# A change to a kernel

A Trainium2 kernel in Tile for eight cores. Each change is traced through the code before it is run; then its result is given, and at the end why.

## The inputs

From the reference program:

~~~python
D_MODEL = 1024
BATCH = 1
SEQ = 128
DEPTH = 1
DEC_BATCH = 1
DEC_SEQ = 512
PAST_LEN = 128
GRID_W = 64
N_DIFF_HEADS = 4
DIFF_HEAD_DIM = 64
ATT_WIDTH = N_DIFF_HEADS * 2 * DIFF_HEAD_DIM
N_FOURIER_GROUPS = 4
FOURIER_GROUP_DIM = 128
FOURIER_WIDTH = N_FOURIER_GROUPS * FOURIER_GROUP_DIM
MIX_WIDTH = ATT_WIDTH + FOURIER_WIDTH
IN_WIDTH = 3 * ATT_WIDTH + FOURIER_WIDTH
ROPE_BASE = 10000.0
Q_BLOCK = 128
N_PEER_HEADS = 8
PEER_KEY_DIM = 256
N_KEYS = 128
N_EXPERTS = N_KEYS * N_KEYS
PEER_TOPK = 16
TOKEN_BLOCK = 128
EPS = 1e-6
kernel_name = "hybrid_diffattn_fnet_peer_dit_step"
_drawn_inputs = setup_float32
def setup_float32(seed: int = 0) -> dict:
    key = jax.random.key(0)
    ks = jax.random.split(key, 24)
    f32 = jnp.float32
    nrm = lambda k, shp, sc: jax.random.normal(k, shp, f32) * sc
    D = D_MODEL
    cshape = (DEC_BATCH, DEPTH, PAST_LEN, N_DIFF_HEADS, 2 * DIFF_HEAD_DIM)
    return {
        "x_prompt": nrm(ks[0], (BATCH, SEQ, D), 1.0),
        "x_sample": nrm(ks[1], (DEC_BATCH, DEC_SEQ, D), 1.0),
        "cache_k": nrm(ks[2], cshape, 1.0),
        "cache_v": nrm(ks[3], cshape, 1.0),
        "c": nrm(ks[4], (DEC_BATCH, D), 1.0),
        "c_ctx": nrm(ks[5], (D,), 1.0),
        "w_mod": nrm(ks[6], (DEPTH, D, 6 * D), D ** -0.5),
        "b_mod": nrm(ks[7], (DEPTH, 6 * D), 0.01),
        "norm1_g": 1.0 + nrm(ks[8], (DEPTH, D), 0.05),
        "w_in": nrm(ks[9], (DEPTH, D, IN_WIDTH), D ** -0.5),
        "lam_q1": nrm(ks[10], (DEPTH, DIFF_HEAD_DIM), 0.1),
        "lam_k1": nrm(ks[11], (DEPTH, DIFF_HEAD_DIM), 0.1),
        "lam_q2": nrm(ks[12], (DEPTH, DIFF_HEAD_DIM), 0.1),
        "lam_k2": nrm(ks[13], (DEPTH, DIFF_HEAD_DIM), 0.1),
        "subln_g": 1.0 + nrm(ks[14], (DEPTH, 2 * DIFF_HEAD_DIM), 0.05),
        "w_fourier": nrm(ks[15], (DEPTH, N_FOURIER_GROUPS, FOURIER_GROUP_DIM, FOURIER_GROUP_DIM), FOURIER_GROUP_DIM ** -0.5),
        "w_out": nrm(ks[16], (DEPTH, MIX_WIDTH, D), MIX_WIDTH ** -0.5),
        "norm2_g": 1.0 + nrm(ks[17], (DEPTH, D), 0.05),
        "w_query": nrm(ks[18], (DEPTH, D, N_PEER_HEADS * PEER_KEY_DIM), D ** -0.5),
        "sub_keys": nrm(ks[19], (DEPTH, N_PEER_HEADS, 2, N_KEYS, PEER_KEY_DIM // 2), (PEER_KEY_DIM // 2) ** -0.5),
        "expert_u": nrm(ks[20], (DEPTH, N_EXPERTS, D), D ** -0.5),
        "expert_v": nrm(ks[21], (DEPTH, N_EXPERTS, D), 0.5),
        "final_g": 1.0 + nrm(ks[22], (D,), 0.05),
    }
def setup_float32(seed=0):
    import zlib
    import numpy as np
    out = dict(_drawn_inputs(seed))
    spreads = {}
    factors = {'lam_q1': 5.712}
    for name, (base, spread) in spreads.items():
        noise = np.random.default_rng([zlib.crc32(name.encode()), seed]).standard_normal(out[name].shape)
        drawn = base * np.exp(spread * noise) if base else spread * noise
        out[name] = __import__('jax').numpy.asarray(drawn.astype(out[name].dtype))
    for name, factor in factors.items():
        out[name] = (out[name] * factor).astype(out[name].dtype)
    return out
def setup_inputs():
    return {k: jnp.asarray(v).astype(jnp.bfloat16) for k, v in setup_float32(0).items()}
~~~

## The kernel

This version passes the check below. Parts that the changes do not touch are left out, as marked.

~~~python
import numpy as np
import concourse.bass as bass
from concourse import mybir
from concourse.kernels.custom_comms.mesh import tile_mesh_einops_device
BF = mybir.dt.bfloat16
F32 = mybir.dt.float32
I32 = mybir.dt.int32
U16 = mybir.dt.uint16
A = mybir.AluOpType
ACT = mybir.ActivationFunctionType
AX = mybir.AxisListType
ALL = [list(range(8))]
EPS = 1e-6
LAM_INIT = 0.2
CORE8 = ("core_a", "core_b", "hbm")
CORE4 = ("core_a", "core_b")
def input_shard_spec():
    return {
        "w_mod": (None, None, CORE8),
        "b_mod": (None, CORE8),
# ... lines 21 to 26 stand in the diff
def _bf(a):
    import ml_dtypes
    return np.ascontiguousarray(np.asarray(a, np.float64).astype(np.float32).astype(ml_dtypes.bfloat16))
def _tables():
    nf = 16
    inv = 10000.0 ** (-np.arange(nf) / nf)
    tok = np.arange(512)
    ar = (tok // 64)[:, None] * inv
    ac = (tok % 64)[:, None] * inv
    ang = np.concatenate([ar, ar, ac, ac], axis=-1)
# ... lines 37 to 58 left out
def kernel(tc, ins, outs):
# ... lines 60 to 65 left out
    d_ones = nc.inline_tensor(ones_np, name="c_ones")
    d_x1 = [nc.dram_tensor(f"x1_rows{i}", [80, 512], F32) for i in range(2)]
    V, S, G, T, SP = nc.vector, nc.scalar, nc.gpsimd, nc.tensor, nc.sync
    ET = mybir.EngineType
    def act(out, in_, func, **k):
        return S.activation(out, in_, func, **k)
    def gate(dma, after):
        tc.add_manual_dep(dma.ins, after.ins.name, mybir.DependencyInfo(mybir.DependencyClass.Sync, mybir.DependencyReason.DATA), reason="order loads behind an exchange")
    import contextlib
    es = contextlib.ExitStack()
    with es:
        pers = es.enter_context(tc.sbuf_pool(name="pers", bufs=1))
        psA = es.enter_context(tc.psum_pool(name="psA", bufs=2))
        psB = es.enter_context(tc.psum_pool(name="psB", bufs=4))
        es.enter_context(tc.manual_schedule(engines={ET.PE, ET.Activation, ET.DVE, ET.SP}))
        def big(name):
            return psA.tile([128, 2, 512], F32, name=name, tag="big")
        def small(shape, dt, name):
# ... lines 84 to 96 stand in the diff
        ones4 = pers.tile([64, 64], F32, name="ones4")
        x1 = pers.tile([80, 1024], F32, name="x1")
# ... lines 99 to 107 stand in the diff
            V.tensor_scalar(tmp, ss, 1.0 / n, EPS, op0=A.mult, op1=A.add)
            G.tensor_tensor(out, tmp, nhalf[0:out.shape[0], :], op=A.pow)
        with tc.sbuf_pool(name="front", bufs=1) as fr, tc.sbuf_pool(name="fr2", bufs=2) as fr2:
            f0cm = tc.sbuf_pool(name="f0", bufs=1)
            f0 = f0cm.__enter__()
            cc = f0.tile([128, 2, 8], BF, name="cc")
            wm = f0.tile([128, 8, 768], BF, name="wm")
            wmv = ins["w_mod"][0].rearrange("(p j) c -> p j c", j=8)
            def load_wm(q):
                SP.dma_start(out=wm[:, :, 256 * q:256 * q + 256], in_=wmv[:, :, 256 * q:256 * q + 256])
            load_wm(0)
            S.dma_start(out=cc[:, 0, :], in_=ins["c_ctx"][:].rearrange("(p j) -> p j", j=8))
            S.dma_start(out=cc[:, 1, :], in_=ins["c"][0].rearrange("(p j) -> p j", j=8))
# ... lines 121 to 126 left out
            S.dma_start(out=cst[:], in_=d_const[:, :])
# ... lines 128 to 132 left out
            G.dma_start(out=vecb[:], in_=ins["b_mod"][0].rearrange("(a p) -> a p", p=128))
            G.dma_start(out=vec[0:8, :], in_=ins["norm1_g"][0].rearrange("(a p) -> a p", p=128))
            G.dma_start(out=vec[8:16, :], in_=ins["norm2_g"][0].rearrange("(a p) -> a p", p=128))
            G.dma_start(out=vec[16:17, :], in_=ins["subln_g"][:, :])
            G.dma_start(out=vec[17:25, :], in_=ins["final_g"][:].rearrange("(a p) -> a p", p=128))
            lq = fr.tile([1, 4, 64], BF, name="lq")
            for i, n in enumerate(("lam_q1", "lam_k1", "lam_q2", "lam_k2")):
                G.dma_start(out=lq[:, i, :], in_=ins[n][0:1, :])
            one1 = fr.tile([1, 128], F32, name="one1")
            V.memset(one1[:], 1.0)
            xt = f0.tile([128, 5, 1024], BF, name="xt")
            xs = ins["x_sample"][0]
            xp = ins["x_prompt"][0]
            xsm = xs[bass.ds(sh * 256, 256), :].rearrange("(a p) d -> p a d", p=128)
            xso = xs[bass.ds(oh * 256, 256), :].rearrange("(a p) d -> p a d", p=128)
            SP.dma_start(out=xt[:, 0, :], in_=xsm[:, 0])
            SP.dma_start(out=xt[:, 1, :], in_=xsm[:, 1])
            SP.dma_start(out=xt[0:64, 4, :], in_=xp[bass.ds(sh * 64, 64), :])
            SP.dma_start(out=xt[64:128, 4, :], in_=xp[bass.ds(oh * 64, 64), :])
            SP.dma_start(out=xt[:, 2, :], in_=xso[:, 0])
            SP.dma_start(out=xt[:, 3, :], in_=xso[:, 1])
            wi = fr.tile([128, 8, 4, 128], BF, name="wi")
            wiv = ins["w_in"][0].rearrange("(a p) (f h c) -> p a f h c", p=128, f=4, h=4)
            wi_dma = []
            for f in (1, 0, 2, 3):
                wi_dma.append(SP.dma_start(out=wi[:, :, f, :], in_=wiv[:, :, f, bass.ds(hh, 1), :].rearrange("p a h c -> p a (h c)")))
            rp = fr.tile([128, 2, 512], BF, name="rp")
            rpv = d_rope[:, :, :].rearrange("k p t -> p k t")
            SP.dma_start(out=rp[:, :, 0:256], in_=rpv[:, :, bass.ds(sh * 256, 256)])
            SP.dma_start(out=rp[:, :, 256:512], in_=rpv[:, :, bass.ds(oh * 256, 256)])
            ck = fr.tile([128, 128], BF, name="ck")
            cv = fr.tile([128, 128], BF, name="cv")
            SP.dma_start(out=ck[:], in_=ins["cache_k"][0, 0, :, 0, :])
            SP.dma_start(out=cv[:], in_=ins["cache_v"][0, 0, :, 0, :])
            wf = fr.tile([128, 128], BF, name="wf")
            SP.dma_start(out=wf[:], in_=ins["w_fourier"][0, 0])
            DT = fr.tile([128, 4, 2, 256], BF, name="DT")
            SP.dma_start(out=DT[:, 0:2], in_=d_dft[bass.ds(sh, 1), bass.ds(sh * 256, 256)].rearrange("o (a p) k t -> p (o a) (k t)", p=128))
            SP.dma_start(out=DT[:, 2:4], in_=d_dft[bass.ds(sh, 1), bass.ds(oh * 256, 256)].rearrange("o (a p) k t -> p (o a) (k t)", p=128))
            DP = fr.tile([128, 2, 64], BF, name="DP")
# ... lines 173 to 186 stand in the diff
            th = f0.tile([128, 2, 8], F32, name="th")
            act(th[:], cc[:], ACT.Tanh, scale=0.5)
            V.tensor_scalar(th[:], th[:], 0.5, 0.5, op0=A.mult, op1=A.add)
            sf = f0.tile([128, 2, 8], F32, name="sf")
            V.tensor_tensor(sf[:], th[:], cc[:], op=A.mult)
            sc = f0.tile([128, 8, 4], BF, name="sc")
            scv = sc[:].rearrange("p j c -> p c j")
            V.tensor_copy(scv[:, 0:2], sf[:])
            V.tensor_tensor(scv[:, 2:4], sf[:], scv[:, 0:2], op=A.subtract)
            xT = fr.tile([128, 8, 768], BF, name="xT")
            ss = fr.tile([128, 5], F32, name="ss")
            rs = fr.tile([128, 5], F32, name="rs")
            rt = fr.tile([128, 5], F32, name="rt")
# ... lines 200 to 207 left out
            def norm_b(t):
                xn = f0.tile([128, 1024], BF, name="xn", bufs=2)
                V.tensor_scalar(xn[:], xt[:, t, :], rs[:, t:t + 1], None, op0=A.mult)
                pt = small([128, 8, 128], BF, "pxt")
                for d in range(8):
                    T.transpose(pt[:, d, :], xn[:, d * 128:(d + 1) * 128], ident)
                XN[t] = pt
            def norm_c(t, eng=None):
                a, b = cols[t]
                (S.copy if eng is S else V.tensor_copy)(xT[:, :, a:b], XN[t][:])
            pvb = small([128, 6], BF, "pvb")
            T.transpose(pvb[:], vecb[:], cst[0:6, 0:6])
            V.tensor_copy(vecT[:, 25:31], pvb[:])
            def warm_pe(n, width=512):
                pwm = big("pwm")
                for _ in range(n):
                    T.matmul(pwm[:, 0, 0:width], ident, cst[:, 0:width], start=True, stop=True)
            warm_pe(2)
            pm = small([128, 6, 4], F32, "pmod")
            for ct in range(6):
                if ct in (2, 4):
                    warm_pe(4 if ct == 2 else 1)
# ... lines 230 to 233 left out
            V.tensor_tensor(mc3, pm[:, :, 0:2], vecT[:, 25:31].unsqueeze(2).broadcast_to([128, 6, 2]), op=A.add)
            mdone = V.tensor_tensor(mc3, pm[:, :, 2:4], mc3, op=A.add)
            tile_mesh_einops_device(tc, modall[:].rearrange("p (r a) c -> p r (a c)", r=8), modc[:], repeat="R p f -> S p R f", replica_groups=ALL)
            gate(wi_dma[0], mdone)
            pv_ = small([128, 25], BF, "pvec")
            T.transpose(pv_[:], vec[:], cst[0:25, 0:25])
            V.tensor_copy(vecT[:, 0:25], pv_[:])
            warm_pe(4)
            A1 = fr.tile([128, 8, 2], F32, name="A1")
            hT = xT
            def modulate(d, lo, hi, c, eng):
                o = hT[:, d, lo:hi]
                if eng is S:
                    act(o, o, ACT.Identity, scale=A1[:, d, c:c + 1], bias=modall[:, d, c:c + 1])
                else:
                    eng.tensor_scalar(o, o, A1[:, d, c:c + 1], modall[:, d, c:c + 1], op0=A.mult, op1=A.add)
            lj = fr.tile([1, 2, 64], F32, name="lj")
            ld = fr.tile([1, 2], F32, name="ld")
# ... lines 252 to 256 left out
            warm_pe(2, 256)
            norm_r(1)
            norm_b(1)
            warm_pe(2, 256)
# ... lines 261 to 263 left out
            warm_pe(2, 256)
            norm_r(2)
            norm_c(1)
            V.tensor_scalar(A1[:], modall[:, 8:16, :], 1.0, None, op0=A.add)
            V.tensor_tensor(A1[:], A1[:], vecT[:, 0:8].unsqueeze(2).broadcast_to([128, 8, 2]), op=A.mult)
# ... lines 269 to 272 left out
            for d in range(8):
                modulate(d, 0, 256, 1, S if d % 2 else V)
                modulate(d, 256, 384, 0, G if d % 2 else (S if d % 4 else V))
            kT = fr.tile([128, 768], BF, name="kT")
            pkA = big("pkA")
            pkB = big("pkB")
            pq = small([128, 320], F32, "pq")
            for d in range(8):
                T.matmul(pkA[:, 0, 0:384], wi[:, d, 1, :], hT[:, d, 0:384], start=(d == 0), stop=(d == 7))
            norm_c(2, S)
# ... lines 283 to 285 left out
            kraw = fr.tile([128, 2, 256], BF, name="kraw")
            qT = fr.tile([128, 320], BF, name="qT")
            qraw = fr.tile([128, 256], BF, name="qraw")
            modulate(0, 384, 640, 1, V)
            modulate(1, 384, 640, 1, S)
# ... lines 291 to 293 left out
            S.copy(kraw[:, 0, :], pkA[:, 0, 0:256])
# ... lines 295 to 298 left out
            S.copy(kT[:, 384:512], pkA[:, 0, 256:384])
            V.tensor_scalar(qT[:, 256:320], pq[:, 256:320], 0.125, None, op0=A.mult)
            vfs = fr.tile([128, 5, 256], BF, name="vfs")
            kvp = fr.tile([64, 256], BF, name="kvp")
            wi3 = wi[:].rearrange("p a f c -> p a (f c)")
            PVF = {}
            def vf(t):
                a, b = cols[t]
                lo = 256 if t < 4 else 128
                pvf = small([128, 512], F32, "pvf")
# ... lines 309 to 311 left out
            def vfc(t):
                S.copy(vfs[:, t, :], PVF[t][:, 256:512])
                if t == 4:
                    S.copy(kvp[:], PVF[t][0:64, 128:384])
            PU = {}
            def utile(a, eng):
                if a not in PU:
                    pu = PU[a] = small([128, 8, 128], BF, "pu")
                    for d in range(8):
                        T.transpose(pu[:, d, :], UN[a][:, d * 128:(d + 1) * 128], ident)
                if eng is None:
                    return
                pu = PU[a]
                return (V.tensor_copy if eng == "v" else S.copy)(UT[:, :, a * 128:a * 128 + 128], pu[:])
            sb = fr.tile([128, 8, 2, 40], BF, name="sb")
# ... lines 327 to 331 left out
            for i in range(3):
                MX[i] = fr.tile([128, 2], F32, name=f"mx{i}")
                ZZ[i] = fr.tile([128, 2], F32, name=f"zz{i}")
                RR[i] = fr.tile([128, 2], F32, name=f"rr{i}")
                SO[i] = fr.tile([128, 1], F32, name=f"so{i}")
                RO[i] = fr.tile([128, 1], F32, name=f"ro{i}")
                TM[i] = fr.tile([128, 1], F32, name=f"tm{i}")
            def scores(i, m):
                r = slice(64 * m, 64 * m + 64)
                if i == 2:
                    p = small([128, 128], F32, "psp")
                    T.matmul(p[0:64, :], qT[r, 256:320], kT[r, 384:512], start=True, stop=True)
                    PS[i, m, "v"] = p[0:64, :]
                else:
                    p = big("ps")
# ... lines 347 to 364 left out
            def sw(i):
                n, k = NQ[i], NK[i]
                V.reciprocal(RR[i][0:n, 1:2], ZZ[i][0:n, 1:2])
                V.tensor_scalar(RR[i][0:n, 0:1], ZZ[i][0:n, 0:1], lam[0:n, :], RR[i][0:n, 1:2], op0=A.mult, op1=A.mult)
                G.tensor_scalar(RR[i][0:n, 1:2], ZZ[i][0:n, 0:1], ZZ[i][0:n, 0:1], EPS, op0=A.mult, op1=A.mult)
                e0, e1 = EE[i, 0][0:n, 0:k], EE[i, 1][0:n, 0:k]
                return V.scalar_tensor_tensor(e1, e1, RR[i][0:n, 0:1], e0, op0=A.mult, op1=A.add)
            def sT(i, eng="s"):
                n, k = NQ[i], NK[i]
                nb = k // 128
                pw = small([128, 5, 128], BF, "pw")
                for b in range(nb):
                    T.transpose(pw[:, b, 0:n], EE[i, 1][0:n, b * 128:(b + 1) * 128], cst[0:n, 0:n])
                wT = fr2.tile([128, 5, 128], BF, name="wT")
                (V.tensor_copy if eng == "v" else S.copy)(wT[:, 0:nb, 0:n], pw[:, 0:nb, 0:n])
                WT[i] = wT
            def spv(i):
                n, nb = NQ[i], NK[i] // 128
                po = small([128, 128], F32, "po")
# ... lines 384 to 389 left out
            def snorm_a(i):
                n = NQ[i]
                V.tensor_scalar(TM[i][0:n, :], SO[i][0:n, :], 1.0 / 128, RR[i][0:n, 1:2], op0=A.mult, op1=A.add)
                G.tensor_tensor(RO[i][0:n, :], TM[i][0:n, :], nhalf[0:n, :], op=A.pow)
            def snorm_b(i):
                n = NQ[i]
                V.tensor_scalar(AN[i][0:n, :], PO[i][0:n, :], RO[i][0:n, :], 1.0 - LAM_INIT, op0=A.mult, op1=A.mult)
            def sout(i):
                n = NQ[i]
                pa = small([128, 128], BF, "pa")
                T.transpose(pa[:, 0:n], AN[i][0:n, :], cst[0:n, 0:n])
                o = sb[:, :, 0, 16 * i:16 * i + 16] if i < 2 else sb[:, :, 0, 32:40]
                return V.tensor_scalar(o, pa[:, 0:n].rearrange("p (r i) -> p r i", r=8), vecT[:, 16:17], None, op0=A.mult)
            PR = {}
            def rope_a(raw, tag):
                pr = PR[tag] = small([128, 256], F32, "prr")
                T.matmul(pr[:], rotm, raw, start=True, stop=True)
            def rope(dst, raw, cs, tag):
# ... lines 408 to 410 left out
                ta = fr.tile([128, 256], BF, name=f"ta{tag}")
                tb = fr.tile([128, 256], BF, name=f"tb{tag}")
                V.tensor_tensor(ta[:], raw, rp[:, 0, cs], op=A.mult)
                V.tensor_tensor(tb[:], pr[:], rp[:, 1, cs], op=A.mult)
                V.tensor_tensor(dst, ta[:], tb[:], op=A.add)
            f0cm.__exit__(None, None, None)
            f1cm = tc.sbuf_pool(name="f1", bufs=1, reuse_waits="tile")
            f1 = f1cm.__enter__()
            wo = f1.tile([128, 8, 1024], BF, name="wo")
            wov = ins["w_out"][0].rearrange("(a p) c -> p a c", p=128)
            for a in range(0, 8, 2):
                SP.dma_start(out=wo[:, a:a + 2, :], in_=wov[:, a:a + 2, :])
            for s_ in range(2):
# ... lines 424 to 429 stand in the diff
            rope(kT[:, 128:384], kraw[:, 0, :], slice(0, 256), 1)
            for d in range(8):
                T.matmul(pkB[:, 1, 0:256], wi[:, d, 1, :], hT[:, d, 384:640], start=(d == 0), stop=(d == 7))
            vf(0)
            S.copy(kraw[:, 1, :], pkB[:, 1, 0:256])
            rope_a(kraw[:, 1, :], 2)
            V.tensor_tensor(lj[:], lqv[:, :, 0, :], lqv[:, :, 1, :], op=A.mult)
            V.tensor_reduce(ld[:], lj[:], axis=AX.X, op=A.add)
            pck = small([128, 128], BF, "pck")
            T.transpose(pck[:], ck[:], ident)
            S.copy(kT[:, 0:128], pck[:])
# ... lines 441 to 452 left out
            V.tensor_scalar(ld[:, 0:1], ld[:, 1:2], ld[:, 0:1], LAM_INIT, op0=A.subtract, op1=A.subtract)
            sexp(0, 0)
            smax(0, 1)
            vf(1)
            pcd = small([128, 256], F32, "pcd")
            T.matmul(pcd[:, 0:128], cdm, wf[:], start=True, stop=True)
# ... lines 459 to 468 stand in the diff
            smax(1, 0)
            sexp(1, 0)
            scores(1, 1)
            smax(1, 1)
            sexp(1, 1)
            sT(2)
# ... lines 475 to 486 left out
            pf = big("pf")
# ... lines 488 to 491 left out
            S.copy(fc[:, 0:512], pf[:, 0, :])
# ... lines 493 to 500 left out
            pfot = big("pfo")
            pfo = pfot[:, 0, 0:320]
            T.matmul(pfo[:, 0:256], cdw[:, 0, :], fc[:, 0:256], start=True, stop=False)
            T.matmul(pfo[:, 0:256], cdw[:, 1, :], fc[:, 256:512], start=False, stop=True)
            T.matmul(pfo[:, 256:320], cdw[:, 0, :], fc[:, 512:576], start=True, stop=False)
            T.matmul(pfo[:, 256:320], cdw[:, 1, :], fc[:, 576:640], start=False, stop=True)
            for b in range(2):
                S.copy(sb[:, :, 1, 16 * b:16 * b + 16], pfo[:, 128 * b:128 * b + 128].rearrange("p (r i) -> p r i", r=8))
            S.copy(sb[:, :, 1, 32:40], pfo[:, 256:320].rearrange("p (r i) -> p r i", r=8))
# ... lines 510 to 521 stand in the diff
            g1row = f1.tile([80, 1024], BF, name="g1row")
            gex = f1.tile([128, 8, 80], BF, name="gex")
            gex2 = pers.tile([128, 2, 3, 2, 16, 2], BF, name="gex2")
            A2 = f1.tile([128, 8, 2], F32, name="A2")
            A2e = f1.tile([128, 8, 80], F32, name="A2e")
            B2e = f1.tile([128, 8, 80], F32, name="B2e")
            def expand(dst, src):
                gate(G.tensor_copy(dst[:, :, 0:64], src[:, :, 1:2].broadcast_to([128, 8, 64])), salast)
                gate(G.tensor_copy(dst[:, :, 64:80], src[:, :, 0:1].broadcast_to([128, 8, 16])), salast)
            expand(gex[:], modall[:, 16:24, :])
            gate(G.tensor_scalar(A2[:], modall[:, 32:40, :], 1.0, None, op0=A.add), salast)
            G.tensor_tensor(A2[:], A2[:], vecT[:, 8:16].unsqueeze(2).broadcast_to([128, 8, 2]), op=A.mult)
            expand(A2e[:], A2[:])
            expand(B2e[:], modall[:, 24:32, :])
            for b in range(2):
# ... lines 537 to 550 stand in the diff
            mvp = mixT[:, :, 64:80].rearrange("p (k h) (s t) -> p k h s t", k=2, s=2)
            for k in range(2):
                mcopy = V.tensor_copy(mvs[:, k], rvv[:, :, :, k, 0:32])
                V.tensor_copy(mvp[:, k], rvv[:, :, :, k, 32:40])
            ss2 = f1.tile([80, 4], F32, name="ss2")
            rs2 = f1.tile([80, 1], F32, name="rs2")
            tm2 = f1.tile([80, 1], F32, name="tm2")
            jk2 = f1.tile([80, 512], BF, name="jk2")
            for k, (lo, hi) in enumerate(((0, 320), (320, 640), (640, 896), (896, 1024))):
                pot = small([128, 512], F32, "po1")
                po = pot[0:80, 0:hi - lo]
                for kt in range(8):
                    T.matmul(po, mixT[:, kt, :], wo[:, kt, lo:hi], start=(kt == 0), stop=(kt == 7))
# ... lines 564 to 576 stand in the diff
            xh = [f1.tile([80, 512], BF, name=f"xh{i}") for i in range(2)]
            ph = [small([128, 4, 80], BF, f"ph{i}") for i in range(2)]
            h2f = [f1.tile([128, 4, 80], F32, name=f"h2f{i}") for i in range(2)]
            V.tensor_scalar(xh[0][:], x1[:, 0:512], rs2[:], None, op0=A.mult)
            V.tensor_scalar(xh[1][:], x1[:, 512:1024], rs2[:], None, op0=A.mult)
            for i in range(2):
                for d in range(4):
# ... lines 584 to 591 stand in the diff
            tile_mesh_einops_device(tc, h2a[1][:].rearrange("p r d t -> p r (d t)"), h2[1][:].rearrange("p d t -> p (d t)"), repeat="R p f -> S p R f", replica_groups=ALL, stream="h1")
            kva = f1.tile([64, 8, 256], BF, name="kva")
            gate(G.tensor_copy(iof[:], iow[:].unsqueeze(2).broadcast_to([128, 128, 16])), h2last)
# ... lines 595 to 603 stand in the diff
            for hf in range(2):
                SP.dma_start(out=d_x1[hf][:, :], in_=x1[:, 512 * hf:512 * hf + 512])
            f1cm.__exit__(None, None, None)
        with tc.sbuf_pool(name="pe0", bufs=1, reuse_waits="tile") as p0:
            rcm2 = tc.sbuf_pool(name="pe2", bufs=2, reuse_waits="tile")
            pe2 = rcm2.__enter__()
# ... lines 610 to 617 stand in the diff
                for k in lists:
                    V.match_replace(wrk[:, k, :], dst[:, k, 0:8], src[:, k, :], low)
                for k in lists:
                    V.max(dst[:, k, 8:16], wrk[:, k, :])
            AC = {}
            def acs(e):
                return acA[:, e, :] if e < 3 else AC[0][:, 640 * (e - 3):640 * (e - 2)]
            def u_mm(pu2, e, i):
                for hf in range(2):
                    for d in range(4):
                        T.matmul(pu2[:, hf, 0:320], UT[:, 4 * i + d, e * 128:(e + 1) * 128], h2a[i][:, hf * 4:hf * 4 + 4, d, :], start=(i == 0 and d == 0), stop=(i == 1 and d == 3))
            def u_act(pu2, e):
                act(acs(e).rearrange("p (a b) -> p a b", a=2), pu2[:, :, 0:320], ACT.Gelu)
            def u_step(e):
                pu2 = big("pu2")
# ... lines 633 to 728 stand in the diff
            XY = []
            def xy(j, part=2):
                sl = slice(16 * CH[j], 16 * CH[j] + 16)
                bc = lambda i: eT[:, i, sl].unsqueeze(1).broadcast_to([128, 128, 16])
                if part != 1:
                    X = pg2_.tile([128, 128, 16], BF, name="X")
                    V.tensor_tensor(X[:], bc(0), iof[:], op=A.is_equal)
                    V.tensor_tensor(X[:], X[:], bc(2), op=A.mult)
# ... lines 737 to 741 left out
            def gmm(j):
                X, Y = XY[j]
                gs = pg2_.tile([128, 8, 16, 16], BF, name="gs")
                for q in range(4):
                    pgt = small([128, 4, 128], F32, "pgt")
                    for i in range(4):
                        T.matmul(pgt[:, i, :], Y[:, :, 4 * q + i], X[:, :, 4 * q + i], start=True, stop=True)
                    S.copy(gs[:].rearrange("p s i t -> p (s i) t")[:, :, 4 * q:4 * q + 4], pgt[:].rearrange("p t i -> p i t"))
                g_ = p0.tile([128, 8, 16, 16], BF, name=f"gr{j}")
                tile_mesh_einops_device(tc, g_[:].rearrange("p r i t -> p r (i t)"), gs[:].rearrange("p s i t -> p s (i t)"), rearrange="R p S f -> S p R f", replica_groups=ALL)
                gr[CH[j]] = g_
# ... lines 753 to 776 stand in the diff
            pe2 = vcm.__enter__()
            x1c = pers.tile([64, 5, 256], F32, name="x1c", tag="ut")
            for hf in range(2):
                SP.dma_start(out=x1c[32 * hf:32 * hf + 32], in_=d_x1[hf][:, :].rearrange("(j p) (q c) -> (p q) j c", j=5, q=2))
            acv = lambda t: t.rearrange("p e (r t) -> p e r t", r=8)
# ... lines 782 to 784 left out
            def mk_aT(j):
                aT = pe2.tile([128, 16, 8, 16], BF, name="aT")
                g_ = gr[j][:].rearrange("p r i t -> p i r t")
                V.tensor_tensor(aT[:, 0:3], acv(acA[:])[:, :, :, 16 * j:16 * j + 16], g_[:, 0:3], op=A.mult)
                for lo, hi in ((3, 14), (14, 16)) if j == CH[0] else ((3, 16),):
                    V.tensor_tensor(aT[:, lo:hi], acv(AC[0][:, 0:8320].rearrange("p (e t) -> p e t", t=640))[:, lo - 3:hi - 3, :, 16 * j:16 * j + 16], g_[:, lo:hi], op=A.mult)
                aTs[j] = aT
            def fin_a(j):
                x2 = x1c[:, j, :]
                tmp = pe2.tile([64, 256], F32, name="tmp")
                last = V.tensor_tensor(tmp[:], reds[j][:], g2c[:, 1 if j < 4 else 0, :], op=A.mult)
                V.tensor_tensor(x2, tmp[:], x2, op=A.add)
# ... lines 797 to 801 left out
            def fin_b(j):
                x2 = x1c[:, j, :]
                r3 = pe2.tile([64, 1], F32, name="r3")
                ps3 = big("ps3")
                T.matmul(ps3[0:64, 0, 0:1], ones4[:], s3s[j][:], start=True, stop=True)
# ... lines 807 to 809 left out
                V.scalar_tensor_tensor(yb[:], x2, r3[:], g2c[:, 2, :], op0=A.mult, op1=A.mult)
                ya = pe2.tile([128, 1024], BF, name="ya")
                for hf in range(2):
                    cs = slice(512 * hf, 512 * hf + 512)
                    if j < 4:
                        tile_mesh_einops_device(tc, ya[:, cs], yb[32 * hf:32 * hf + 32, :], repeat="R (p q) c -> S (R p) (q c)", sizes={"q": 2}, replica_groups=ALL, stream=f"ag{hf}")
                    else:
                        for s_ in range(2):
                            r0 = 32 * hf + 16 * s_
                            tile_mesh_einops_device(tc, ya[64 * s_:64 * s_ + 64, cs], yb[r0:r0 + 16, :], repeat="R (p q) c -> S (R p) (q c)", sizes={"q": 2}, replica_groups=ALL, stream=f"ag{hf}")
                yas[j] = ya
            def fin_c(j, after=None):
                o = SP.dma_start(out=outs[1][0, 128 * j:128 * j + 128, :] if j < 4 else outs[0][0], in_=yas[j][:])
                if after is not None:
                    gate(o, after)
            mk_aT(CH[0])
            mk_aT(CH[1])
            for n, j in enumerate(CH):
# ... lines 828 to 830 left out
                for k, (lo, hi) in enumerate(((0, 512), (512, 1024)) if n < 4 else ((0, 512), (512, 768), (768, 1024))):
                    pvv = small([128, 512], F32, "pvv")
# ... lines 833 to 840 left out
                    S.copy(part[:, lo:hi], pvv[:, 0:hi - lo])
                    if hi % 512 == 0:
                        hf = hi // 512 - 1
                        tile_mesh_einops_device(tc, red[32 * hf:32 * hf + 32, :], part[:, 512 * hf:512 * hf + 512], reduce="R (S p) (q c) -> S (p q) c", sizes={"q": 2}, op=A.add, replica_groups=ALL, stream="rs")
# ... lines 845 to 852 left out
~~~

## The check

Each version is built for the chip and then run in the instruction-level simulator with its race detector on. The run must end, and the outputs must be finite and agree with the reference within bounds. A version can fail by a data race, a semaphore race, a deadlock, NaN or inf, wrong values, a read of memory that it has not written, or a refusal by the build. The simulator fills memory that was never written with NaN and refuses most reads of bytes that still belong to an earlier tile. Tile gives a tile its slot at its first write; tiles of one tag take their slots in the order in which the code first writes them, while other ready work may be reordered; a deadlock over slots is found when the kernel is built. The race detector takes semaphore waits and drains, with what follows from them, as order. Queue order serves between TensorE's matmuls and transposes, except in the row-tile case below; on another engine it does not order a compute instruction's write after an earlier compute instruction's read, whatever the distance. It also counts as data races, when nothing orders them, two engines on one PSUM bank and 32-partition quadrant, reads included; two matmuls from different row tiles of one tiling mode into one bank and quadrant; and two Pool instructions in which different Q7 cores both read or both write the same 16 partitions, the cores being counted from each operand's start partition. A wait on an engine's compute instruction covers its earlier compute instructions. Most reads of SBUF or PSUM bytes last written under another tensor's name are refused, padding included.

## Change 1, to the kernel above

~~~diff
--- before.py
+++ after.py
@@ -21,6 +21,8 @@
         "cache_k": (None, None, None, CORE4, None),
         "cache_v": (None, None, None, CORE4, None),
         "w_fourier": (None, CORE4, None, None),
+        "w_query": (None, None, CORE8),
+        "sub_keys": (None, CORE8, None, None, None),
         "expert_u": (None, CORE8, None),
         "expert_v": (None, CORE8, None),
     }
@@ -84,13 +86,13 @@
             return psB.tile(shape, dt, name=name, tag="small")
         UT = pers.tile([128, 8, 2048], BF, name="UT", tag="ut")
         big32 = pers.tile([128, 16, 1024], BF, name="big32", tag="wq")
-        WQ = big32[:].rearrange("p (d a) c -> p d (a c)", a=2)
+        wq = pers.tile([128, 8, 256], BF, name="wq")
         cst = pers.tile([128, 512], BF, name="cst")
         ident = cst[:, 0:128]
         rotm = cst[:, 128:256]
         cdm = cst[:, 256:384]
         nsd = cst[:, 384:512]
-        skT = pers.tile([128, 16, 128], BF, name="skT")
+        skT = pers.tile([128, 2, 128], BF, name="skT")
         modall = pers.tile([128, 48, 2], F32, name="modall")
         vecT = pers.tile([128, 31], F32, name="vecT")
         g2c = pers.tile([64, 3, 256], BF, name="g2c")
@@ -99,9 +101,9 @@
         nhalf = pers.tile([128, 1], F32, name="nhalf")
         lam = pers.tile([128, 1], F32, name="lam")
         iof = pers.tile([128, 128, 16], BF, name="iof")
-        io4 = pers.tile([80, 512], I32, name="io4")
+        io4 = pers.tile([128, 512], I32, name="io4")
         acA = pers.tile([128, 3, 640], BF, name="acA")
-        qTs = pers.tile([128, 16, 80], BF, name="qTs")
+        qTs = pers.tile([128, 2, 640], BF, name="qTs")
         h2 = [pers.tile([128, 4, 80], BF, name=f"h2_{i}") for i in range(2)]
         h2a = [pers.tile([128, 8, 4, 80], BF, name=f"h2a_{i}") for i in range(2)]
         def rstd(out, ss, n, tmp):
@@ -173,14 +175,13 @@
             SP.dma_start(out=DP[0:64], in_=d_dfp[bass.ds(sh, 1), bass.ds(sh * 64, 64)].rearrange("o p k t -> (o p) (k t)"))
             SP.dma_start(out=DP[64:128], in_=d_dfp[bass.ds(sh, 1), bass.ds(oh * 64, 64)].rearrange("o p k t -> (o p) (k t)"))
             uv = ins["expert_u"][0].rearrange("(a p) d -> p a d", p=128)
-            UN1 = fr.tile([128, 5, 1024], BF, name="UN1")
-            UN = [big32[:, a, :] for a in range(4)] + [UN1[:, a, :] for a in range(5)]
-            for a in range(0, 4, 2):
-                SP.dma_start(out=big32[:, a:a + 2, :], in_=uv[:, a:a + 2, :])
-            for a in range(0, 4, 2):
-                SP.dma_start(out=UN1[:, a:a + 2, :], in_=uv[:, a + 4:a + 6, :])
+            UN = [big32[:, a, :] for a in range(16)]
+            def load_u(a):
+                return SP.dma_start(out=big32[:, a:a + 2, :], in_=uv[:, a:a + 2, :])
+            load_u(0)
+            load_u(2)
             xo = fr.tile([80, 1024], BF, name="xo")
-            skn = fr.tile([128, 16, 128], BF, name="skn")
+            skn = fr.tile([128, 2, 128], BF, name="skn")
             G.iota(io4[:], pattern=[[0, 4], [1, 128]], base=0, channel_multiplier=0)
             iow = fr.tile([128, 128], I32, name="iow")
             G.iota(iow[:], pattern=[[1, 128]], base=0, channel_multiplier=0)
@@ -424,6 +425,11 @@
                 for b in range(2):
                     SP.dma_start(out=xo[32 * s_ + 16 * b:32 * s_ + 16 * b + 16, :], in_=xs[bass.ds(pid * 16 + (256 * s_ + 128 * b), 16), :])
                 SP.dma_start(out=xo[64 + 8 * s_:72 + 8 * s_, :], in_=xp[bass.ds(pid * 8 + 64 * s_, 8), :])
+            skd = SP.dma_start(out=skn[:], in_=ins["sub_keys"][0, 0].rearrange("p n k -> n p k"))
+            SP.dma_start(out=ones4[:], in_=d_ones[:, :])
+            SP.dma_start(out=wq[:], in_=ins["w_query"][0].rearrange("(a p) c -> p a c", p=128))
+            load_u(4)
+            load_u(6)
             cdw = fr.tile([128, 2, 128], BF, name="cdw")
             fc = fr.tile([128, 640], BF, name="fc")
             rope(qT[:, 0:256], qraw[:], slice(0, 256), 0)
@@ -459,10 +465,8 @@
             T.matmul(pcd[:, 128:256], nsd, wf[:], start=True, stop=True)
             plam = small([128, 1], F32, "plam")
             T.matmul(plam[:], one1[:], ld[:, 0:1], start=True, stop=True)
-            utile(0, None)
             sexp(0, 1)
             S.copy(cdw[:].rearrange("p a b -> p (a b)"), pcd[:])
-            utile(0, "s")
             V.tensor_copy(lam[:], plam[:])
             sw(2)
             scores(1, 0)
@@ -510,12 +514,9 @@
             sout(0)
             snorm_b(1)
             salast = sout(1)
-            skd = SP.dma_start(out=skn[:].rearrange("p a b -> p (a b)"), in_=ins["sub_keys"][0].rearrange("h p (a b) k -> (h p a) (b k)", b=16))
-            SP.dma_start(out=ones4[:], in_=d_ones[:, :])
-            wqv = ins["w_query"][0].rearrange("(a p) c -> p a c", p=128)
-            for d in (4, 5, 6, 7, 2, 3):
-                q_ = SP.dma_start(out=WQ[:, d, :], in_=wqv[:, d, :])
-                if d == 5:
+            for a in range(8, 16, 2):
+                q_ = load_u(a)
+                if a == 8:
                     gate(q_, salast)
             rv = f1.tile([128, 8, 2, 40], BF, name="rv")
             tile_mesh_einops_device(tc, rv[:].rearrange("p r k t -> p r (k t)"), sb[:].rearrange("p r k t -> p r (k t)"), rearrange="R p S f -> S p R f", replica_groups=ALL)
@@ -537,14 +538,20 @@
                 for c in range(3):
                     src = modall[:, 40:48, c] if c < 2 else vecT[:, 17:25]
                     gate(G.tensor_copy(gex2[:, b, c], src.rearrange("p (h q b) -> p b h q", h=2, b=2)[:, b].unsqueeze(2).broadcast_to([128, 2, 16, 2])), salast)
-            utile(1, "s")
-            warm_pe(2)
+            psk = small([128, 2, 128], BF, "psk")
+            for i in range(2):
+                T.transpose(psk[:, i, :], skn[:, i, :], ident)
+            S.copy(skT[:], psk[:])
+            utile(0, "v")
+            utile(1, "v")
+            utile(2, "s")
+            utile(3, "v")
             for hf in range(2):
                 pg = small([128, 512], F32, "pg")
                 for d in range(4):
                     T.matmul(pg[0:80, d * 128:(d + 1) * 128], gex[:, hf * 4 + d, :], ident, start=True, stop=True)
                 S.copy(g1row[:, hf * 512:hf * 512 + 512], pg[0:80, :])
-            utile(2, "v")
+            utile(4, "s")
             mixT = f1.tile([128, 8, 80], BF, name="mixT")
             rvv = rv[:].rearrange("p (h s) k t -> p h s k t", s=2)
             mvs = mixT[:, :, 0:64].rearrange("p (k h) (s t) -> p k h s t", k=2, s=2)
@@ -564,13 +571,8 @@
                 V.tensor_tensor(x1[:, lo:hi], po, g1row[:, lo:hi], op=A.mult)
                 (G if k < 2 else V).tensor_tensor(x1[:, lo:hi], x1[:, lo:hi], xo[:, lo:hi], op=A.add)
                 act(jk2[:, 0:hi - lo], x1[:, lo:hi], ACT.Square, accum_out=ss2[:, k:k + 1])
-            def psk_(g, eng):
-                psk = small([128, 8, 128], BF, "psk")
-                for i in range(8):
-                    T.transpose(psk[:, i, :], skn[:, g * 8 + i, :], ident)
-                (V.tensor_copy if eng == "v" else S.copy)(skT[:].rearrange("p h (a b) -> p b h a", b=16)[:, 8 * g:8 * g + 8], psk[:].rearrange("p b (h a) -> p b h a", a=8))
-            utile(3, "s")
-            utile(4, "s")
+            utile(5, "s")
+            utile(6, "s")
             warm_pe(4)
             V.tensor_reduce(tm2[:], ss2[:], axis=AX.X, op=A.add)
             rstd(rs2[:], tm2[:], 1024, tm2[:])
@@ -584,8 +586,6 @@
                     T.transpose(ph[i][:, d, :], xh[i][:, d * 128:(d + 1) * 128], cst[0:80, 0:80])
             V.tensor_tensor(h2f[0][:], ph[0][:], A2e[:, 0:4], op=A.mult)
             V.tensor_tensor(h2[0][:], h2f[0][:], B2e[:, 0:4], op=A.add)
-            for d in range(2):
-                SP.dma_start(out=WQ[:, d, :], in_=wqv[:, d, :])
             tile_mesh_einops_device(tc, h2a[0][:].rearrange("p r d t -> p r (d t)"), h2[0][:].rearrange("p d t -> p (d t)"), repeat="R p f -> S p R f", replica_groups=ALL, stream="h0")
             V.tensor_tensor(h2f[1][:], ph[1][:], A2e[:, 4:8], op=A.mult)
             h2last = V.tensor_tensor(h2[1][:], h2f[1][:], B2e[:, 4:8], op=A.add)
@@ -595,9 +595,8 @@
             kvl = f1.tile([64, 256], BF, name="kvl")
             V.tensor_copy(kvl[:], kvp[:])
             tile_mesh_einops_device(tc, kva[:], kvl[:], repeat="R p f -> S p R f", replica_groups=ALL)
-            utile(5, "s")
-            psk_(0, "s")
-            utile(6, "v")
+            for a in range(7, 14):
+                utile(a, "v" if a in (9, 11, 13) else "s")
             for i in range(2):
                 for s in range(2):
                     SP.dma_start(out=outs[2 + i][0, 0, s * 64:s * 64 + 64, :, :], in_=kva[:].rearrange("p (h s) f -> p h s f", s=2)[:, :, s, i * 128:(i + 1) * 128])
@@ -610,8 +609,8 @@
             rcm = tc.sbuf_pool(name="pe1", bufs=1, reuse_waits="tile")
             pe = rcm.__enter__()
             vv = ins["expert_v"][0].rearrange("(a p) d -> p a d", p=128)
-            s_sb = pe.tile([80, 16, 128], F32, name="s_sb")
-            v16 = pe.tile([80, 16, 16], F32, name="v16")
+            s_sb = pe.tile([128, 10, 128], F32, name="s_sb")
+            v16 = pe.tile([128, 10, 16], F32, name="v16")
             def top2(dst, src, wrk, low, lists):
                 for k in lists:
                     V.max(dst[:, k, 0:8], src[:, k, :])
@@ -633,96 +632,88 @@
                 for i in range(2):
                     u_mm(pu2, e, i)
                 u_act(pu2, e)
-            for g in range(4):
-                pq2 = small([128, 4, 80], F32, "pq2")
-                for i in range(4):
-                    hp = g * 4 + i
-                    for d in (0, 1, 2, 3, 4, 5, 6, 7):
-                        T.matmul(pq2[:, i, :], WQ[:, d, hp * 128:(hp + 1) * 128], h2[d // 4][:, d % 4, :], start=(d == 0), stop=(d == 7))
-                if g == 1:
-                    psk_(1, "v")
-                S.copy(qTs[:, g * 4:g * 4 + 4, :], pq2[:])
-            AC[0] = pers.tile([128, 16384], BF, name="ac", tag="wq")
-            unl = AC[0][:, 8320:15488].rearrange("p (a c) -> p a c", c=1024)
-            q_ = SP.dma_start(out=UN1[:, 4, :], in_=uv[:, 8, :])
-            gate(q_, h2last)
-            for a in range(7):
-                SP.dma_start(out=unl[:, a, :], in_=uv[:, 9 + a, :])
-            UN += [unl[:, a, :] for a in range(7)]
+            pq2 = [big(f"pq2_{c}") for c in range(2)]
+            for i in range(2):
+                for c in range(2):
+                    for hf in range(2):
+                        for d in range(4):
+                            T.matmul(pq2[c][:, hf, 0:320], wq[:, 4 * i + d, c * 128:(c + 1) * 128], h2a[i][:, hf * 4:hf * 4 + 4, d, :], start=(i == 0 and d == 0), stop=(i == 1 and d == 3))
+            for c in range(2):
+                S.copy(qTs[:, c, :].rearrange("p (a b) -> p a b", a=2), pq2[c][:, :, 0:320])
             VV = p0.tile([128, 16, 1024], BF, name="VV")
             for g in range(0, 16, 2):
                 SP.dma_start(out=VV[:, g:g + 2, :], in_=vv[:, g:g + 2, :])
-            for g in range(4):
+            u_step(0)
+            for g in range(3):
+                nt = 2 if g < 2 else 1
                 pss = small([128, 512], F32, "pss")
-                for i in range(4):
-                    T.matmul(pss[0:80, i * 128:(i + 1) * 128], qTs[:, g * 4 + i, :], skT[:, g * 4 + i, :], start=True, stop=True)
-                V.scalar_tensor_tensor(s_sb[:, g * 4:g * 4 + 4, :].rearrange("p a b -> p (a b)").bitcast(I32), pss[0:80, :].bitcast(I32), -128, io4[:], op0=A.bitwise_and, op1=A.bitwise_or)
-                top2(v16, s_sb, s_sb, -3.0e38, range(4 * g, 4 * g + 4))
-            pu01 = [big(f"pu2_{e}") for e in range(2)]
-            for i in range(2):
-                for e in range(2):
-                    u_mm(pu01[e], e, i)
-            for e in range(2):
-                u_act(pu01[e], e)
+                for i in range(nt):
+                    for c in range(2):
+                        T.matmul(pss[:, i * 256 + c * 128:i * 256 + c * 128 + 128], qTs[:, c, 128 * (2 * g + i):128 * (2 * g + i) + 128], skT[:, c, :], start=True, stop=True)
+                w = 256 * nt
+                V.scalar_tensor_tensor(s_sb[:, g * 4:g * 4 + 2 * nt, :].rearrange("p a b -> p (a b)").bitcast(I32), pss[:, 0:w].bitcast(I32), -128, io4[:, 0:w], op0=A.bitwise_and, op1=A.bitwise_or)
+                top2(v16, s_sb, s_sb, -3.0e38, range(4 * g, 4 * g + 2 * nt))
+            u_step(1)
+            utile(14, "s")
             u_step(2)
-            utile(7, "s")
+            utile(15, "s")
+            AC[0] = pers.tile([128, 13 * 640], BF, name="ac", tag="wq")
             pg2 = big("pg2")
             for b in range(2):
                 for c in range(3):
                     T.matmul(pg2[0:64, b, c * 128:(c + 1) * 128], gex2[:, b, c].rearrange("p h a q -> p (h a q)"), ident, start=True, stop=True)
             S.copy(g2c[:].rearrange("p c (b k) -> p b c k", b=2), pg2[0:64, :, 0:384].rearrange("p b (c k) -> p b c k", c=3))
             u_step(3)
-            utile(8, "s")
-            u_step(4)
-            ii = pe.tile([80, 256], I32, name="ii")
+            ii = pe.tile([128, 160], I32, name="ii")
             V.tensor_scalar(ii[:], v16[:].rearrange("p a b -> p (a b)").bitcast(I32), 127, None, op0=A.bitwise_and)
-            fi = pe.tile([80, 8, 2, 16], F32, name="fi")
+            fi = pe.tile([128, 5, 2, 16], F32, name="fi")
             V.tensor_copy(fi[:].rearrange("p a b c -> p (a b c)"), ii[:])
             V.tensor_scalar(fi[:, :, 0, :], fi[:, :, 0, :], 128.0, 128.0, op0=A.mult, op1=A.add)
             v4 = v16[:].rearrange("p (h b) r -> p h b r", b=2)
-            cand = pe.tile([80, 8, 54], F32, name="cand")
-            code = pe.tile([80, 8, 54], F32, name="code")
+            cand = pe.tile([128, 5, 54], F32, name="cand")
+            code = pe.tile([128, 5, 54], F32, name="code")
             for (i0, ni, nj, o) in ((0, 1, 16, 0), (1, 1, 8, 16), (2, 2, 5, 24), (4, 4, 3, 34), (8, 8, 1, 46)):
                 for dst_, src in ((cand, v4), (code, fi[:])):
                     V.tensor_tensor(
                         dst_[:, :, o:o + ni * nj].rearrange("p h (i j) -> p h i j", j=nj),
-                        src[:, :, 0, i0:i0 + ni].unsqueeze(3).broadcast_to([80, 8, ni, nj]),
-                        src[:, :, 1, 0:nj].unsqueeze(2).broadcast_to([80, 8, ni, nj]), op=A.add)
-            t16 = pe.tile([80, 8, 16], F32, name="t16")
-            cw = pe.tile([80, 8, 54], F32, name="cw")
-            for h in range(0, 8, 4):
-                top2(t16, cand, cw, -3.0e38, range(h, h + 4))
-            mk = pe.tile([80, 8, 54], F32, name="mk")
-            V.tensor_tensor(mk[:], cand[:], t16[:, :, 15:16].broadcast_to([80, 8, 54]), op=A.is_ge)
-            V.tensor_tensor(cand[:], cand[:], t16[:, :, 0:1].broadcast_to([80, 8, 54]), op=A.subtract)
+                        src[:, :, 0, i0:i0 + ni].unsqueeze(3).broadcast_to([128, 5, ni, nj]),
+                        src[:, :, 1, 0:nj].unsqueeze(2).broadcast_to([128, 5, ni, nj]), op=A.add)
+            t16 = pe.tile([128, 5, 16], F32, name="t16")
+            cw = pe.tile([128, 5, 54], F32, name="cw")
+            for h in range(0, 5, 5):
+                top2(t16, cand, cw, -3.0e38, range(h, h + 5))
+            mk = pe.tile([128, 5, 54], F32, name="mk")
+            V.tensor_tensor(mk[:], cand[:], t16[:, :, 15:16].broadcast_to([128, 5, 54]), op=A.is_ge)
+            V.tensor_tensor(cand[:], cand[:], t16[:, :, 0:1].broadcast_to([128, 5, 54]), op=A.subtract)
             act(cand[:], cand[:], ACT.Exp)
             V.tensor_tensor(cand[:], cand[:], mk[:], op=A.mult)
-            zz = pe.tile([80, 8], F32, name="zz")
+            zz = pe.tile([128, 5], F32, name="zz")
             V.tensor_reduce(zz[:], cand[:], axis=AX.X, op=A.add)
             V.reciprocal(zz[:], zz[:])
-            key = pe.tile([80, 8, 54, 2], U16, name="key")
-            V.tensor_tensor(key[:].bitcast(BF)[:, :, :, 0], cand[:], zz[:].unsqueeze(2).broadcast_to([80, 8, 54]), op=A.mult)
+            key = pe.tile([128, 5, 54, 2], U16, name="key")
+            V.tensor_tensor(key[:].bitcast(BF)[:, :, :, 0], cand[:], zz[:].unsqueeze(2).broadcast_to([128, 5, 54]), op=A.mult)
             V.tensor_tensor(key[:, :, :, 1], code[:], mk[:], op=A.mult)
             kf = key[:].rearrange("p h c b -> p h (c b)").bitcast(F32)
-            k16 = pe.tile([80, 8, 16], F32, name="k16")
-            for h in range(0, 8, 4):
-                top2(k16, kf, cw, -1.0, range(h, h + 4))
+            k16 = pe.tile([128, 5, 16], F32, name="k16")
+            for h in range(0, 5, 5):
+                top2(k16, kf, cw, -1.0, range(h, h + 5))
             kk = k16[:].rearrange("p h k -> p (h k)")
-            ex = pe.tile([80, 2, 128], I32, name="ex")
+            ex = pe.tile([128, 2, 80], I32, name="ex")
             V.tensor_scalar(ex[:, 0, :], kk.bitcast(I32), 23, None, op0=A.logical_shift_right)
             V.tensor_scalar(ex[:, 1, :], kk.bitcast(I32), 16, 127, op0=A.logical_shift_right, op1=A.bitwise_and)
-            exb = pe.tile([80, 3, 128], BF, name="exb")
-            V.tensor_scalar(exb[:, 0, :], ex[:, 0, :], -1.0, None, op0=A.add)
-            V.tensor_copy(exb[:, 1, :], ex[:, 1, :])
-            V.tensor_copy(exb[:, 2, :], kk.bitcast(BF).rearrange("p (k b) -> p k b", b=2)[:, :, 0])
-            for e in range(5, 8):
+            exb = pe.tile([128, 5, 3, 16], BF, name="exb")
+            V.tensor_scalar(exb[:, :, 0, :], ex[:, 0, :].rearrange("p (h k) -> p h k", k=16), -1.0, None, op0=A.add)
+            V.tensor_copy(exb[:, :, 1, :], ex[:, 1, :].rearrange("p (h k) -> p h k", k=16))
+            V.tensor_copy(exb[:, :, 2, :], kk.bitcast(BF).rearrange("p (h k b) -> p h k b", b=2, k=16)[:, :, :, 0])
+            for e in range(4, 8):
                 u_step(e)
-                utile(4 + e, "s")
-            pe3 = small([128, 3, 80], BF, "pe3")
-            for i in range(3):
-                T.transpose(pe3[:, i, :], exb[:, i, :], cst[0:80, 0:80])
+            pe3 = small([128, 640], BF, "pe3")
+            for i in range(5):
+                T.transpose(pe3[0:48, i * 128:i * 128 + 128], exb[:, i].rearrange("p c k -> p (c k)"), ident)
+            el = pers.tile([48, 640], BF, name="el")
+            V.tensor_copy(el[:], pe3[0:48, :])
             eT = pers.tile([128, 3, 80], BF, name="eT")
-            V.tensor_copy(eT[:], pe3[:])
+            tile_mesh_einops_device(tc, eT[:], el[:].rearrange("q (s t) -> q s t", s=8), rearrange="R (c p) S f -> S (R p) c f", sizes={"c": 3}, replica_groups=ALL)
             pg2_ = pe2
             gr = {}
             CH = [4, 0, 1, 2, 3]
@@ -753,24 +744,20 @@
             xy(0)
             xy(1)
             u_step(8)
-            utile(12, "s")
             u_step(9)
-            utile(13, "s")
+            u_step(10)
             gmm(0)
-            u_step(10)
-            utile(14, "s")
+            u_step(11)
             xy(2)
             gmm(1)
             xy(3)
-            u_step(11)
-            utile(15, "s")
+            u_step(12)
             gmm(2)
-            u_step(12)
+            u_step(13)
             xy(4)
             gmm(3)
-            u_step(13)
+            u_step(14)
             gmm(4)
-            u_step(14)
             u_step(15)
             rcm.__exit__(None, None, None)
             vcm = tc.sbuf_pool(name="pv", bufs=2, reuse_waits="tile")
~~~

### Trace

1. The diff, hunk by hunk.
   - Spec: `w_query` is sharded by 8 on its columns and `sub_keys` on heads.
   - Persistent tiles: `WQ` (a view of `big32`) goes and a tile `wq` [128,8,256] arrives; `skT` is [128,2,128]; `io4` has 128 partitions; `qTs` is [128,2,640].
   - Front loads: `UN1` goes, `UN` is 16 slices of `big32`, `load_u(0)` and `load_u(2)` are issued; `skn` is [128,2,128].
   - After the `xo` loads: DMAs of `skn`, `ones4` and `wq`, then `load_u(4)` and `load_u(6)`.
   - `utile(0)` leaves the score phase.
   - After `salast`: `load_u(8)` to `load_u(14)`, the first one gated.
   - `psk`, `utile` 0 to 4, then 5 and 6, then 7 to 13 take new places.
   - PEER: all 640 tokens for one head, `pq2` in two "big" tiles, five token blocks, `AC[0]` of 8320 columns under tag "wq", a new tile `el`, and an exchange into `eT`.
   - Tail: `utile(12)` to `utile(15)` go from here and the `u_step` calls shift.

2. Shapes of the query product. The shard of `w_query` is 2048/8 = 256 columns, one head with two 128-wide halves. `wq[:, 4 * i + d, c * 128:(c + 1) * 128]` is [128,128]; the moving operand `h2a[i][:, hf * 4:hf * 4 + 4, d, :]` is 4 × 80 = 320 columns. For c=0, hf=0, `start` falls at i=0,d=0 and `stop` at i=1,d=3. Four groups are open together: 2 tiles × 2 values of `hf`. Each `hf` plane is 512 F32 = 2 KiB, a bank of its own, so no `start` clears another group's bits; the Trainium skill's PSUM page limits that clearing to one bank. This closes.

3. Scores. For g=0, nt=2, the columns are i·256+c·128, which are lists 0 to 3; g=1 gives lists 4 to 7; g=2 has nt=1, w=256, lists 8 and 9. `s_sb` has 10 lists. `v4` splits them into h=5 blocks and b=2 halves, which agrees with 2i+c. `io4[:, 0:w]` repeats 0..127. `skn` holds n on partitions, so the transposes put k on partitions of `skT`, as `qTs` has. The shapes and indices agree.

4. Candidates and exchange. `kk` is [128,80], `ex` is [128,2,80], and `exb` [128,5,3,16] is written in all three planes before it is read. Each transpose has input [128,48] and output [48,128]; `pe3` takes 640 × 2 = 1280 bytes, within a bank. Only `pe3[0:48]` is read, and it is written for i = 0 to 4. `el` has partition c·16+k and free index s·80+t, where a token is r·80+t from `h2a`. The exchange puts it at partition R·16+k, plane c, column t, the layout that `xy` reads through `eT[:, i, sl]`. The helper's body is not printed; the existing `"R (p q) c -> S (R p) (q c)"` also moves part of the partition index to the free dimension.

5. Expert tiles. `u_step(0)` to `u_step(2)` write `acA`; `u_step(3)` is the first write of `AC[0]`, at offset 0, and e=15 ends at 640·13 = 8320, exactly its width. `utile(15)` is the last reader of `big32`, and it precedes `u_step(3)`. Every `UT` column block is written before its `u_step`: block 13 in the front part, 14 and 15 before `u_step(3)`. `x1c` still takes the "ut" slot after `u_step(15)`.

6. Space. Persistent: wq +4096, skT −3584, el +1280, which is +1792 bytes, if `wq` has a place of its own. The front loses 10240 for `UN1` and 3584 for `skn`; the `pe1` tiles shrink. The totals cannot be formed from the printed lines, and the growth is small.

7. Slots of the new persistent names. The lines are:
   `big32 = pers.tile([128, 16, 1024], BF, name="big32", tag="wq")`
   `wq = pers.tile([128, 8, 256], BF, name="wq")`
   The second gives no tag. A tile's default tag comes from its name, and here the variable and `name=` are both `wq`. Does it then fall under the explicit tag "wq" of `big32`, in a pool with `bufs=1`? Nothing printed separates default tags from explicit ones, so the two tiles and `AC[0]` share one slot, sized to the largest at 32768 bytes. In the old code no such name existed: `WQ` was only a view of `big32`.

8. The consequence, in order of first writes. `load_u(0)` writes `big32` first and it takes the slot. The next first write under the tag is `SP.dma_start(out=wq[:], ...)`. It needs `big32` released, and the release depends on all its accessors. Those include `load_u(4)` and `load_u(6)`, directly after the `wq` DMA on SP, then the four loads behind `salast`, and the reads in `utile(0)` to `utile(15)`. SP is in `manual_schedule`, so its code order is kept. The `wq` load waits for `big32` to end, while the accesses that end it stand behind that load in the same queue.

9. Could the cycle open through another engine? No: `utile(4)` needs `UN[4]`, which only `load_u(4)` writes. On TensorE too, the `pq2` matmuls read `wq` ahead of `utile(14)` and `utile(15)`, which still read `big32`. That is a second cycle, independent of SP's order.

10. Other new names under the default rule: `el`, `psk` and `pe3`. `el` meets no explicit tag; `psk` and `pe3` go through `small` under tag "small". For `psk` and `utile`, every "small" tile has a reader in V or S that precedes later demands in code order; the two `ph` tiles are live together, in a pool with `bufs=4`, and their readers in V precede the next demand. The moved `skn` and `ones4` loads precede their readers, and Tile orders those. Nothing else fails there.

11. Weighing. The arithmetic of the head-sharded rewrite holds together as far as it is printed. The certain fault on every schedule is the tag collision of `wq` with `big32`: a one-slot tag holds a live tile while another is demanded between its accesses. The forecast is that slot allocation finds a deadlock when the kernel is built. The remaining doubt is whether an untagged name really shares the explicit tag's slots.

Verdict before the run: it deadlocks (chance of passing: 10 in 100).

### Result

The version deadlocked.

~~~text
concourse.bass_interp.DeadlockException: Deadlock detected!
Tile wq_107 (needed by I-470, InstDMACopy from kernel.py::430) is waiting for a slot of tag 'wq' (without tag= or offset=, a tile's tag is its name) of pool 'pers' (bufs=1); all of that tag's slots are held by big32_106.
If the tiles on a line above must be live at the same time, raise bufs= for their tag or give some of them another tag.
Core 0, ins I-471, InstDMACopy from kernel.py::180 deadlocked waiting for instruction I-470, InstDMACopy from kernel.py::430 to start in instruction I-471
Core 0, ins I-472, InstDMACopy from kernel.py::180 deadlocked waiting for instruction I-471, InstDMACopy from kernel.py::180 to start in instruction I-472
Core 0, ins I-694, InstDMACopy from kernel.py::180 deadlocked waiting for instruction I-472, InstDMACopy from kernel.py::180 to start in instruction I-694
Core 0, ins I-782, InstMatmult from kernel.py::322 deadlocked waiting for instruction I-471, InstDMACopy from kernel.py::180 to complete in instruction I-782
Core 0, ins I-783, InstMatmult from kernel.py::322 deadlocked waiting for instruction I-471, InstDMACopy from kernel.py::180 to complete in instruction I-783
Core 0, ins I-783, InstMatmult from kernel.py::322 deadlocked waiting for instruction I-782, InstMatmult from kernel.py::322 to start in instruction I-783
Core 0, ins I-784, InstMatmult from kernel.py::322 deadlocked waiting for instruction I-471, InstDMACopy from kernels/tile
~~~

## Trying a fix

Steps 7 and 8 found this fault: wq_107 is the untagged tile wq, whose default tag is its name, and big32_106 holds the only slot of tag 'wq' in pers. I-470 is the wq load; I-471, I-472 and I-694 are later load_u DMAs behind it on SP. The repair needs a separate tag for wq.

~~~diff
--- before.py
+++ after.py
@@ -87,5 +87,5 @@
         UT = pers.tile([128, 8, 2048], BF, name="UT", tag="ut")
         big32 = pers.tile([128, 16, 1024], BF, name="big32", tag="wq")
-        wq = pers.tile([128, 8, 256], BF, name="wq")
+        wq = pers.tile([128, 8, 256], BF, name="wq", tag="wqh")
         cst = pers.tile([128, 512], BF, name="cst")
         ident = cst[:, 0:128]
~~~

With tag "wqh" the tile has a slot of its own, so its load waits for no reader of big32, and tag "wq" serves only big32 and then AC[0], whose first write follows utile(15). The new slot costs 4096 bytes per partition, against 3584 saved by skT and the loss of UN1 in front. The risk is a second fault behind the first: the exchange into eT with its split partition index, a slot of "small", or a space total that unprinted lines decide. Chance of passing: 66 in 100.

The patched version passed the check.

The run confirms that a separate tag ends the slot deadlock and that no other fault stops the patched version under the check; it was not run on a chip. The patch cures the fault and keeps the whole change and its early loads. The try says that the repair needs a separate tag; the message also names a higher `bufs=` for the tag, which was not run and would add a second slot of 32768 bytes per partition. It gives up 4096 bytes per partition of `pers`, and the space total and the exchange into `eT`, named as risks, did not fail. The printed lines show no second place to mend.

## Why change 1 failed

The rule that decides the case is printed in the message: without `tag=` or `offset=` a tile's tag is its name. Where a tag has one slot, two tiles that must be live together therefore need different tags, or a higher `bufs=` for that tag. Before the change, `WQ` was a view of `big32`, so it needed no slot, and the only other tile of that tag, `AC[0]`, came after the last use of `big32`.

On a chip. The build stops while the instructions are being ordered, so no program exists and nothing reaches a chip.

The trace in hindsight. Steps 7 and 8 hold, and so does step 9's remark on `UN[4]`. The message settles the doubt of step 11: an untagged name does share an explicit tag's slot.

The 8320 columns of step 5, the 1280 bytes of step 4 and the +1792 bytes of step 6 are correct on a recount. The last figure carried its own condition, that `wq` has a place of its own, which the patched version meets. Step 4 left the exchange helper's body open, and the pass of the patched version supports its reading in the simulator.

Step 10 errs in a detail: `psk` and `pe3` are not new names, since the removed lines carry both. It also passes over the new `pq2_0` and `pq2_1`, which go through `big` under tag "big". Its conclusion that nothing else fails there stands.

To carry over. When a change adds an untagged tile to a pool, compare its name with every explicit `tag=` in that pool. If they match, check whether the tiles that hold all of the tag's slots, here the one slot of `bufs=1`, still have accesses that cannot run until the new tile's first write has, as in this kernel, where they stand behind it or behind one of its readers in a queue whose code order `manual_schedule` keeps.
